# A change to a kernel

A Trainium2 kernel in Tile. Each change is traced through the code before it is run; then its result is given, and at the end why.

## The inputs

From the reference program:

~~~python
D_MODEL = 1024
BATCH = 1
SEQ = 512
DEPTH = 1
D_HEAD = 64
NSA_HEADS = 8
NSA_KV_HEADS = 2
NSA_GROUP = NSA_HEADS // NSA_KV_HEADS
D_NSA = NSA_HEADS * D_HEAD
D_KV = NSA_KV_HEADS * D_HEAD
N_BRANCH = 3
N_GATES = NSA_HEADS * N_BRANCH
CMP_BLOCK = 32
CMP_STRIDE = 16
CMP_HIDDEN = 256
SEL_BLOCK = 64
SEL_TOPK = 16
WINDOW = 512
Q_BLOCK = 64
GMLP_GROUPS = 8
GMLP_GROUP_DIM = 64
D_GMLP = GMLP_GROUPS * GMLP_GROUP_DIM
CHUNK = 128
D_MIX = D_NSA + D_GMLP
D_PROJ = D_NSA + 6 * D_KV + N_GATES + 2 * D_GMLP
SPLITS = (D_NSA, D_NSA + D_KV, D_NSA + 2 * D_KV, D_NSA + 3 * D_KV, D_NSA + 4 * D_KV, D_NSA + 5 * D_KV, D_NSA + 6 * D_KV, D_NSA + 6 * D_KV + N_GATES)
REL_BUCKETS = 32
REL_MAX_DIST = 128
D_FF = 2816
CONV_WIDTH = 3
EPS = 1e-6
NEG_INF = -1e30
FORCED_SCORE = 1e4
_first_inputs = first_inputs
_narrow_inputs = first_inputs
DEPTH_2 = 2
CHUNK_2 = 64
Q_BLOCK_2 = 128
ROPE_THETA = 10000.0
RMS_EPS = 1e-6
A_HEADS = D_MODEL // 128
A_HEAD_DIM = 64
IDX_HEADS = 8
def setup_inputs(seed=0):
    out = dict(first_inputs(seed))
    for name, value in second_inputs(seed + 1).items():
        if name != "x":
            out[name + "_2"] = value
    for name, value in third_inputs(seed + 2).items():
        if name != "x":
            out[name + "_3"] = value
    return out
def setup_inputs(seed=0):
    import zlib
    import numpy as np
    out = dict(_drawn_inputs(seed))
    spreads = {}
    factors = {'cmp_b1_k': 3.767, 'k_norm_cmp': 2.838}
    for name, (base, spread) in spreads.items():
        noise = np.random.default_rng([zlib.crc32(name.encode()), seed]).standard_normal(out[name].shape)
        drawn = base * np.exp(spread * noise) if base else spread * noise
        out[name] = jnp.asarray(drawn.astype(out[name].dtype))
    for name, factor in factors.items():
        out[name] = (out[name] * factor).astype(out[name].dtype)
    return out
~~~

## The kernel

This version passes the check below. Parts that the changes do not touch are left out, as marked.

~~~python
import math
from collections import deque
from contextlib import ExitStack
from functools import partial
import numpy as np
import concourse.bacc as bacc
import concourse.bass as bass
import concourse.tile as tile
from concourse import mybir
from concourse.bass_utils import run_bass_kernel_spmd
F32 = mybir.dt.float32
F32R = mybir.dt.float32r
# ... lines 13 to 17 left out
P = 128
T = 512
KT = 8
NT = 4
EPS = 1e-6
BIG = 1e30
FF = 22
# ... lines 25 to 32 left out
def colvec(v):
    return np.ascontiguousarray(np.asarray(v).reshape(-1, P).T)
class Pack:
    def __init__(self):
        self.parts, self.off, self.n = [], {}, 0
    def add(self, name, a):
        a = np.asarray(a, np.float32)
        self.off[name] = (self.n, a.shape[1])
        self.parts.append(a)
        self.n += a.shape[1]
    def array(self):
        return np.ascontiguousarray(np.concatenate(self.parts, axis=1))
def rel_buckets(dist):
    d = np.maximum(dist, 1).astype(np.float32)
    lb = 16 + (np.log(d / np.float32(16)) / np.float32(math.log(8.0)) * np.float32(16)).astype(np.int32)
    lb = np.clip(lb, 16, 31)
    return np.where(dist < 16, np.maximum(dist, 0), lb)
def prep(i):
    a = {}
    i = {k: np.asarray(v) for k, v in i.items()}
# ... lines 53 to 59 stand in the diff
    cst.add("blk2", blk2)
    cst.add("triu", np.triu(np.ones((P, P))))
    cst.add("tneg", np.where(np.triu(np.ones((P, P))) > 0, 0.0, -BIG))
    cst.add("ge31", (np.arange(P) >= 31).astype(np.float32)[:, None])
    dist = 511 - np.arange(640)
# ... lines 65 to 67 left out
    a["cst"] = cst.array()
# ... lines 69 to 72 left out
    kc, vc, ks, vs, kw, vw = (w[:, 512 + 128 * j : 640 + 128 * j] for j in range(6))
    gates = w[:, 1280:1304]
    u, v = w[:, 1304:1816], w[:, 1816:2328]
    a["b1_win"] = kpieces(np.concatenate([kc, vc, q, ks, kw, u], 1))
# ... lines 77 to 83 left out
    up = kpieces(wu).reshape(2, FF, P, 1024).transpose(1, 0, 2, 3)
# ... lines 85 to 93 left out
    for nm, src in (("gq", "q_norm"), ("gks", "k_norm_slc"), ("gkw", "k_norm_win"), ("gkc", "k_norm_cmp")):
        c.add(nm, np.tile(i[src][0], 2)[:, None])
    cw = i["conv_w"][0].reshape(3, 2, FF, P).transpose(3, 2, 1, 0).reshape(P, FF * 6)
# ... lines 97 to 109 left out
    sb = np.repeat(i["sgu_b"][0].reshape(4, 2, 1, P), 64, axis=2).transpose(1, 2, 0, 3).reshape(P, 512)
    a["b1_sgub"] = np.ascontiguousarray(sb)
    a["b1_c"], a["b1_d"], a["b1_e"] = c.array(), d.array(), e.array()
    for l in range(2):
        w = i["w_in_2"][l]
        qa, ka, va, iq, ik, iw, qb, kb, vb = np.split(w, np.cumsum([512, 512, 512, 256, 32, 8, 512, 512])[:8], axis=1)
        n = f"b2{l}_"
        a[n + "win"] = kpieces(np.concatenate([iq, ik, ik, ik, ik, qa, ka, qb, kb], 1))
# ... lines 118 to 121 left out
        up = np.stack([kpieces(i["w_gate_2"][l]), kpieces(i["w_up_2"][l])], 1)
        a[n + "wup"] = np.ascontiguousarray(up).reshape(2 * FF, P, 1024)
        a[n + "wdn"] = kpieces(i["w_down_2"][l])
    c2 = Pack()
    for l in range(2):
        c2.add(f"g_mix{l}", colvec(i["g_mix_2"][l]))
        c2.add(f"g_ffn{l}", colvec(i["g_ffn_2"][l]))
        c2.add(f"g_sub{l}", colvec(i["g_subln_2"][l]))
        lam = np.concatenate([i[f"lam_{s}_2"][l] for s in ("q1", "q2", "k1", "k2")])
        a[f"b2{l}_lam"] = np.ascontiguousarray(np.broadcast_to(lam, (P, 256)))
# ... lines 132 to 141 stand in the diff
        half = np.where(sw % dim < dim // 2, -1.0, 1.0).astype(np.float32)[:, None]
        a[f"b2_cos{dim}"] = np.ascontiguousarray(np.cos(ang)[sw % (dim // 2)])
        a[f"b2_sin{dim}"] = np.ascontiguousarray(np.sin(ang)[sw % (dim // 2)] * half)
    cm = np.zeros((P, T), np.float32)
    cm[:64, 448:] = BIG
    a["b2_cmask"] = cm
    w = i["w_in_3"][0]
    z, xbc, dt, qkv, gz, ga, gb, gs, gg = np.split(
# ... lines 150 to 155 left out
    up = kpieces(i["w_ffn_in_3"][0]).reshape(2, FF, P, 1024).transpose(1, 0, 2, 3)
    a["b3_wup"] = np.ascontiguousarray(up).reshape(2 * FF, P, 1024)
    a["b3_wdn"] = kpieces(i["w_ffn_down_3"][0])
    c3 = Pack()
    c3.add("g_mix", colvec(i["norm_mix_w_3"][0]))
    c3.add("g_ffn", colvec(i["norm_ffn_w_3"][0]))
    c3.add("g_out", colvec(i["final_norm_w_3"]))
    c3.add("cw", np.concatenate([i["gdn_conv_w_3"][0], i["ssm_conv_w_3"][0]], 1).reshape(4, 36, P).transpose(2, 1, 0).reshape(P, 144))
    c3.add("cb", colvec(i["ssm_conv_b_3"][0]))
    c3.add("d", colvec(np.repeat(i["ssm_d_3"][0], 64)))
    c3.add("nw_ssm", colvec(i["ssm_norm_w_3"][0]))
    c3.add("nw_gdn", colvec(i["gdn_norm_w_3"][0]))
# ... lines 168 to 174 stand in the diff
        self.tc, self.nc, self.aps, self.offs = tc, tc.nc, aps, offs
        self.ctx = ctx
        self.uid = 0
        self.sb = ctx.enter_context(tc.tile_pool(name="sb", bufs=1))
        self.ps = ctx.enter_context(tc.tile_pool(name="ps", bufs=1, space=PSUM))
        self.nsplit = 0
    def n(self, s):
        self.uid += 1
        return f"{s}_{self.uid}"
    def t(self, shape, tag=None, bufs=None, dt=F32, name="t"):
        nm = self.n(name)
        return self.sb.tile(shape, dt, name=nm, tag=tag or nm, bufs=bufs or 1)
    def make_slots(self, n):
        self.slots = deque(range(n))
        self.rings = {}
        self.owned = {}
    def t512(self, dt=F32, name="t"):
        k = self.slots.popleft()
        v = self.t([P, T], tag=f"slot{k}", dt=dt, name=name)
        self.owned[id(v)] = (v, k)
        return v
    def free(self, *items):
        for it in items:
            if isinstance(it, (list, tuple)):
                self.free(*it)
            elif it is not None:
# ... lines 201 to 209 stand in the diff
            if n:
                self.rings[kind] = deque(self.slots.popleft() for _ in range(n))
    def r512(self, kind, dt=F32):
        ring = self.rings[kind]
        ring.rotate(-1)
        return self.t([P, T], tag=f"slot{ring[-1]}", dt=dt, name=kind)
    def small(self, n, dt=F32, name="sm"):
        return self.t([P, n], tag=f"small{n}", bufs=8 if n <= 8 else 2, dt=dt, name=name)
    def banks(self, **kinds):
        self.bank = {k: deque(v) for k, v in kinds.items()}
    def pst(self, kind="mm", name="p"):
        ring = self.bank[kind]
        ring.rotate(-1)
        return self.ps.tile([P, T], F32, name=self.n(name), tag=f"bank{ring[-1]}", bufs=1)
    def load_t512(self, name):
        tl = self.t512(name=name)
        self.nc.sync.dma_start(tl, self.aps[name])
        return tl
    def load_pack(self, name, shared=None):
        ap = self.aps[name]
        if shared is not None:
            shared.append(self.t512(name="pack"))
            tl = shared[-1][:, : ap.shape[1]]
        else:
            tl = self.t([P, ap.shape[1]], tag="pack_" + name, name="pack")
        self.nc.sync.dma_start(tl, ap)
        return {k: tl[:, o : o + n] for k, (o, n) in self.offs[name].items()}
# ... lines 237 to 246 stand in the diff
    def split(self, src, name="s", tiles=None):
        hi = self.t512(F32R, name + "h") if tiles is None else tiles[0]
        lo = self.t512(F32R, name + "l") if tiles is None else tiles[1]
        self.nc.scalar.copy(hi, src)
        self.nc.vector.tensor_tensor(lo, src, hi.bitcast(F32), op=ALU.subtract)
        return hi, lo
    def lin_T(self, ap, xs, tag="mm", piece=None):
        nk = len(xs)
        out = self.pst(tag)
        k = 0
        while k < nk:
            c = min(8, nk - k)
            wh, wl = piece or self.load_piece(ap[:, k * P : (k + c) * P])
            for j in range(c):
                s = slice(j * P, (j + 1) * P)
                self.mm3(out, (wh[:, s], wl[:, s]), xs[k + j], k + j == 0, k + j == nk - 1)
            k += c
        return out
    def lin_tok(self, ap, n, xs, done):
        c = 1024 // n
        pieces = [self.load_piece(ap[:, k * n : min(k + c, KT) * n]) for k in range(0, KT, c)]
        mm = self.nc.tensor.matmul
        for tt in range(NT):
            ps = self.pst("mm")[:, :n]
            ts = slice(tt * P, (tt + 1) * P)
# ... lines 272 to 278 left out
    def scaled(self, o, scale, name):
        t = self.t512(F32R, name + "h"), self.t512(F32R, name + "l")
        self.norm_in(o, scale, *t)
        return t
    def mm3(self, out, w, x, start=True, stop=True):
        mm = self.nc.tensor.matmul
        mm(out, w[0], x[0], start=start, stop=False)
        mm(out, w[0], x[1], start=False, stop=False)
        mm(out, w[1], x[0], start=False, stop=stop)
    def scores(self, q, k, qt, masks, mx, sm):
# ... lines 289 to 295 left out
        tb = []
# ... lines 297 to 306 left out
    def turned(self, t, qt):
        nc = self.nc
        n = P * (qt + 1)
        pt = self.pst("tr", "tr")
        for kt in range(qt + 1):
            ks = slice(kt * P, (kt + 1) * P)
            nc.tensor.transpose(pt[:, ks], t[:, ks], self.C["ident"])
# ... lines 314 to 323 left out
        for _ in range(3):
# ... lines 325 to 327 left out
    def bcast_cols(self, col_of_tt, tag="at"):
        ps = self.pst(tag, "bc")
        for tt in range(NT):
            self.nc.tensor.matmul(ps[:, tt * P : (tt + 1) * P], col_of_tt(tt), self.C["ident"], start=True, stop=True)
        return ps
    def bcast_pairs(self, cols, tag="at"):
        e = self.tmp(name="bexp").rearrange("p (t h d) -> p t h d", t=NT, h=2)
        self.nc.vector.tensor_copy(e, cols.unsqueeze(3).to_broadcast([P, NT, 2, 64]))
        return self.bcast_cols(lambda tt: e[:, tt].rearrange("p h d -> p (h d)"), tag)
    def stat(self, scale=None, ways=1):
        return {"acc": [], "n": 0, "scale": scale, "ways": ways}
    def stat_add(self, st, k, src):
        nc = self.nc
        scale = 1.0 if st["scale"] is None else st["scale"][:, k : k + 1]
        accs, i = st["acc"], st["n"] % st["ways"]
        if len(accs) <= i:
            accs.append(self.t512(name="sqacc"))
            nc.scalar.activation(accs[i], src, AF.Square, scale=scale)
        else:
            sq = self.tmp(name="sq")
            nc.scalar.activation(sq, src, AF.Square, scale=scale)
            eng = nc.vector if i else nc.gpsimd
            eng.tensor_tensor(accs[i], accs[i], sq, op=ALU.add)
        st["n"] += 1
    def col_sums(self, *accs):
        ps = self.pst("at", "ss")
# ... lines 354 to 360 stand in the diff
    def stat_end(self, st):
        v = self.small(4)
        self.nc.vector.tensor_scalar(v, self.col_sums(*st["acc"]), 1.0 / 1024, EPS, op0=ALU.mult, op1=ALU.add)
        self.free(st["acc"])
        r = self.t([P, NT], tag="rcol", bufs=4, name="rcol")
        self.rsqrt(r, v)
        return r
    def bcast_row(self, r):
        pb = self.bcast_cols(lambda tt: r[:, tt : tt + 1].to_broadcast([P, P]))
        rbc = self.t512(name="rbc")
        self.nc.scalar.copy(rbc, pb)
        return rbc
    def norm_in(self, x, g, hi, lo):
        self.nc.scalar.activation(hi, x, AF.Copy, scale=g)
# ... lines 375 to 390 stand in the diff
        D = self.load_pack("b1_d", b1_late)
        D.update(self.load_pack("b1_e", b1_late))
        rcol = self.stat_end(st)
        rbc = self.bcast_row(rcol)
        def proj(m, piece=None):
            ps = self.lin_T(win[m], xg, piece=piece)
            o = self.t512(name=f"pr{m}")
            nc.vector.tensor_tensor(o, ps, rbc, op=ALU.mult)
            return o
        qk, pss = [], self.pst("qss", "qss")
        def proj_qk(m):
            qk.append(proj(2 + m))
            sq = self.tmp(name="qsq")
            nc.scalar.activation(sq, qk[m], AF.Square)
            for tt in range(NT):
                nc.tensor.matmul(
                    pss[:, tt * 12 + 2 * m : tt * 12 + 2 * m + 2], sq[:, tt * P : (tt + 1) * P], C["blk2"],
                    start=True, stop=True,
                )
        def windows(src, s):
# ... lines 411 to 422 left out
            return [self.split(b.rearrange("p j n -> p (j n)"), "blk") for b in blk]
        hts = []
        def hidden(blk, s):
            ps = self.pst("hd", "hid")
            w1 = self.aps["b1_cw1" + s]
            for c in range(4):
                w = self.load_piece(w1[:, c * 1024 : (c + 1) * 1024])
# ... lines 430 to 434 left out
            h = self.r512("cmp")[:64, :256]
            nc.vector.tensor_tensor(h, ps[:64, :256], D["b1" + s][:64], op=ALU.add)
            h2 = self.gelu2(h, self.r512("cmp")[:64, :256])
            pt = self.pst("hd", "hT")
            for j in range(2):
                nc.tensor.transpose(pt[:, j * 64 : (j + 1) * 64], h2[:, j * P : (j + 1) * P], C["ident"][:64, :64])
            hT = self.t512(name="hT")
            hts.append(hT)
# ... lines 443 to 449 stand in the diff
            proj_qk(m)
        hT = hidden(kblk, "k")
        w2 = D["w2k"].rearrange("p (j m) -> p j m", j=2)
        ps = self.pst("hd", "kcmp")
        for j in range(2):
            nc.tensor.matmul(ps[:, :64], w2[:, j], hT[:, j], start=j == 0, stop=j == 1)
        kcr = self.r512("cmp")[:, :64]
        nc.vector.tensor_copy(kcr, ps[:, :64])
# ... lines 458 to 464 stand in the diff
        rk = self.small(1)
        self.rsqrt(rk, vk)
        ps = self.pst("hd", "kcb")
        nc.tensor.matmul(ps[:, :64], rk[:64].to_broadcast([64, P]), C["ident"][:64, :64], start=True, stop=True)
        kcn = self.r512("cmp")[:, :64]
        nc.vector.scalar_tensor_tensor(kcn, kcr, B["gkc"], ps[:, :64], op0=ALU.mult, op1=ALU.mult)
        kc2 = self.split(kcn, tiles=[self.t([P, 64], dt=F32R, name="kcp") for _ in range(2)])
# ... lines 472 to 478 left out
        for g in range(2):
            hrep = self.r512("cmp")[:, :256].rearrange("p (j r n) -> p j r n", j=2, r=4)
            nc.vector.tensor_copy(hrep, hT[:, :, 32 * g : 32 * g + 32].unsqueeze(2).to_broadcast([P, 2, 4, 32]))
# ... lines 482 to 515 left out
        for h in range(8):
            rh = rd[h : h + 1, :]
            for j, (c0, n) in enumerate(((0, 512), (512, 128))):
# ... lines 519 to 522 left out
                row = self.r512("cmp")[:, :n]
# ... lines 524 to 536 left out
        for m in range(6):
            pb = self.bcast_pairs(r48.rearrange("p (t c) -> p t c", t=NT)[:, :, 2 * m : 2 * m + 2])
# ... lines 539 to 543 left out
        self.banks(mm=(0, 1, 2), at=(3, 4), hd=(5,), rel=(6, 7))
        for qt in range(NT):
            nv = 8 * qt + 7
            for g in range(2):
                ps = self.pst("rel", "sc")
                hs, ts, ns = slice(64 * g, 64 * g + 64), slice(qt * P, (qt + 1) * P), slice(32 * g, 32 * g + nv + 1)
# ... lines 550 to 555 left out
                mx = self.small(4)
# ... lines 557 to 562 left out
                sm = self.small(4)
                for r in range(4):
                    nc.scalar.activation(
                        pc[:, r, :nv], pc[:, r, :nv], AF.Exp, bias=mx[:, r : r + 1], scale=-1.0,
                        accum_out=sm[:, r : r + 1],
# ... lines 568 to 576 left out
                pt = self.pst("hd", "pcT")
                nc.tensor.transpose(pt[:, :P], pc.rearrange("p r n -> p (r n)"), C["ident"])
# ... lines 579 to 581 left out
        ss, g2 = self.small(4), []
# ... lines 583 to 595 left out
        for tt in range(NT):
# ... lines 597 to 631 left out
        mix = [None] * KT
        self.banks(mm=(0, 1), s=(2, 3, 4), tr=(5, 6), o=(7,), at=(2, 3, 4))
        self.set_ring(cmp=0, stile=6, pts=6)
        for r in range(4):
            O = self.pst("o", "O")
            for g in range(2):
                nc.tensor.matmul(O[64 * g : 64 * g + 64], vpad[:, g, r], pcT[g], start=True, stop=False)
            for br in range(2):
                for qt in range(NT):
                    N = P * (qt + 1)
                    mx, sm, f = self.small(2), self.small(2), self.small(2)
                    tb = self.scores(
# ... lines 644 to 648 left out
                    pts = []
# ... lines 650 to 652 left out
                    for kt in range(qt + 1):
                        for g in range(2):
                            nc.tensor.matmul(
                                O[64 * g : 64 * g + 64, qt * P : N],
                                vtok[kt][:, br * P + 64 * g : br * P + 64 * g + 64], pts[g][:, kt * P : (kt + 1) * P],
                                start=False, stop=br == 1 and qt == 3 and kt == 3,
                            )
            self.free(qs[r], strip[r], strip[4 + r])
            mix[r] = self.split(O, "o")
# ... lines 662 to 665 left out
            else:
                ms = ((0, 1, 2), (3, 4, 5), (6, 7))[r - 1]
                self.out_proj(x, self.aps["b1_wout"][:, :, 512:], mix[4:], None, [], ms)
        self.free(ks, pcT, vtk, vps, mix[4:])
        self.set_ring(stile=0, pts=0)
        mix = mix[:4]
        st = self.stat()
        hg = self.out_proj(x, self.aps["b1_wout"][:, :, :512], mix, B["g_ffn"], [st])
# ... lines 674 to 714 stand in the diff
        rbc = self.bcast_row(rcol)
        def table(name):
            t = self.t512(name="tab")
            nc.sync.dma_start(t, self.aps[name])
            nc.vector.tensor_tensor(t, t, rbc, op=ALU.mult)
# ... lines 720 to 727 stand in the diff
        def doneA(tt, ps):
            nc.vector.tensor_scalar(
                iw[:, tt], ps[:, :8], rcol[:, tt : tt + 1], 1.0 / 16, op0=ALU.mult, op1=ALU.mult
# ... lines 731 to 737 stand in the diff
            nc.vector.match_replace(sc, m8, sc, -3e38)
        for qt in range(1, NT):
            N = P * (qt + 1)
            sc = self.t512(name="isc")
            msl.append(sc)
            for h in range(8):
                hs = slice(32 * (h % 4), 32 * (h % 4) + 32)
                ps = self.pst("s", "is")
                self.mm3(ps[:, :N], [p[hs, qt * P : N] for p in idx[h // 4]], [p[hs, :N] for p in idx[2]])
                w = iw[:, qt, h : h + 1]
                if h == 0:
                    nc.vector.tensor_scalar(sc[:, :N], ps[:, :N], 0.0, w, op0=ALU.max, op1=ALU.mult)
                else:
                    r = self.tmp(name="relu")
                    nc.scalar.activation(r[:, :N], ps[:, :N], AF.Relu)
                    nc.vector.scalar_tensor_tensor(sc[:, :N], r[:, :N], w, sc[:, :N], op0=ALU.mult, op1=ALU.add)
            nc.gpsimd.memset(sc[:64, N - 64 : N], -BIG)
            masks.append(sc[:, :N])
            top += [partial(top8, sc[:, :N]) for _ in range(16)]
            top.append(
                partial(nc.vector.tensor_scalar, sc[:, :N], sc[:, :N], -2e38, BIG, op0=ALU.is_gt, op1=ALU.mult)
# ... lines 759 to 765 stand in the diff
        vB = [self.t512(name="vB") for _ in range(NT)]
        for c in range(2):
            self.lin_tok(
                A["wtC"][:, c * 2048 : (c + 1) * 2048], 256, xg,
                lambda tt, ps: nc.scalar.activation(
                    vB[tt][:, c * 256 : (c + 1) * 256], ps, AF.Copy, scale=rcol[:, tt : tt + 1]
# ... lines 772 to 774 left out
        lp = self.tmp(name="lam")
        nc.sync.dma_start(lp[:, :256], self.aps[f"b2{l}_lam"])
        nc.vector.tensor_tensor(lp[:, :128], lp[:, :128], lp[:, 128:256], op=ALU.mult)
        ls, nlam = self.small(2), self.t([P, 1], tag="nlam", bufs=2, name="nlam")
        nc.vector.tensor_reduce(ls, lp[:, :128].rearrange("p (a d) -> p a d", a=2), axis=AX.X, op=ALU.add)
        le = self.small(2)
        nc.scalar.activation(le, ls, AF.Exp)
        nc.vector.scalar_tensor_tensor(nlam, le[:, 1:2], -lam_init, le[:, :1], op0=ALU.add, op1=ALU.subtract)
        gsub = self.t([P, 1], tag="gsub", bufs=2, name="gsub")
# ... lines 784 to 818 stand in the diff
                nc.vector.reciprocal(f, sm)
                pts = []
                for g in range(2):
                    nc.vector.tensor_scalar(tb[g][:, :N], tb[g][:, :N], f[:, g : g + 1], None, op0=ALU.mult)
                    pts.append(self.turned(tb[g], qt))
                for kt in range(qt + 1):
                    for g in range(2):
                        nc.tensor.matmul(
# ... lines 827 to 834 stand in the diff
            if u < 7:
                qk.append(heads(*order[u + 1]))
            if u == 6:
# ... lines 838 to 855 stand in the diff
        st2 = self.stat()
        hg = self.out_proj(x, A["wout"][:, :, :512], mix, G[f"g_ffn{l}"], [st2])
        self.free(mix)
        rbc2 = self.bcast_row(self.stat_end(st2))
# ... lines 860 to 871 stand in the diff
            nc.scalar.activation(out, out, AF.Silu)
        return out
    def block3(self, x, xg, rcol, Q, g_next, stats):
        nc, C = self.nc, self.C
        mm = nc.tensor.matmul
        win = self.aps["b3_win"]
        c4 = lambda ap: ap.rearrange("p (c i) -> p c i", c=NT)
# ... lines 879 to 885 stand in the diff
            t = self.r512("row")
            full = rows[:, :]
            nc.sync.dma_start(t[:, c0:], bass.AP(full.tensor, full.offset + r * T + c0, [[0, P], [1, T - c0]]))
            return t
        def to_rows(cols, n, r0):
            ps = self.pst("at", "rows")
            for tt in range(NT):
                nc.tensor.transpose(ps[:n, ts(tt)], cols[:, tt], C["ident"])
            t = self.tmp(name="rowt")[:n]
            nc.scalar.copy(t, ps[:n])
            nc.sync.dma_start(rows[r0 : r0 + n, :], t)
        ps = self.pst("at")
        wh, wl = self.load_piece(self.aps["b3_wsm"])
        for k in range(KT):
            s = slice(k * 32, (k + 1) * 32)
            self.mm3(ps[:32], (wh[:, s], wl[:, s]), xg[k], k == 0, k == KT - 1)
        raw = self.tmp(name="sv")[:32]
        nc.scalar.copy(raw, ps[:32])
        ps = self.pst("at", "svT")
        for tt in range(NT):
            nc.tensor.transpose(ps[:, tt * 32 : tt * 32 + 32], raw[:, ts(tt)], C["ident"][:32, :32])
# ... lines 907 to 923 left out
        nc.scalar.activation(y, y, AF.Exp, scale=-1.0)
# ... lines 925 to 938 left out
        ps = self.pst("at", "cum")
# ... lines 940 to 946 left out
        ps = self.pst("at", "last")
        mm(cols(ps), C["ident"][:, 127:128].to_broadcast([P, P]), cum2, start=True, stop=True)
        nc.vector.tensor_tensor(eend, cols(ps), cumc, op=ALU.subtract)
        nc.scalar.activation(eend, eend, AF.Exp)
        nc.scalar.activation(elast, cols(ps), AF.Exp)
        def decay(h, out):
            row = spread(h)
            for tt in range(NT):
                nc.vector.scalar_tensor_tensor(
                    out[:, ts(tt)], row[:, ts(tt)], cumc[:, tt, h : h + 1], C["tneg"], op0=ALU.subtract, op1=ALU.min
# ... lines 957 to 962 left out
        dA, dE = (self.tc.dram_tile([8, P, T], F32, name=n) for n in ("dA", "dE"))
        dK = self.tc.dram_tile([8, P, T], F32, name="dK")
# ... lines 965 to 967 left out
        AT, pss = {}, self.pst("ss", "kss")
        for h in range(8):
            k = self.conv4(8 + h, self.lin_T(win[8 + h], xg), rbc, Q, self.t512(name="k"))
            nc.sync.dma_start(dK[h], k)
            sq = self.tmp(name="ksq")
# ... lines 973 to 979 stand in the diff
            nc.sync.dma_start(dE[h], e)
            AT[h] = self.t512(name="AT")
            nc.vector.tensor_tensor(AT[h], kk, e, op=ALU.mult)
        nc.vector.tensor_scalar(k32, pss[:, :32], EPS, None, op0=ALU.add)
        nc.vector.reciprocal(rr, k32)
# ... lines 985 to 990 left out
        for h in range(8):
            nc.vector.tensor_tensor(AT[h], AT[h], spread(48 + h), op=ALU.mult)
            for b in range(4):
                nc.sync.dma_start(sysap(dAT, h, b), c4(AT[h])[32 * b : 32 * b + 32, :, 32 * b : 32 * b + 32])
            nc.sync.dma_start(dA[h], AT[h])
            self.free(AT[h])
        self.set_ring(subst=2)
        sa, sT = ([self.t512(name="sys") for _ in range(2)] for _ in range(2))
        r16 = lambda ap: ap.rearrange("p (j i) -> p j i", j=16)
        half = lambda d, c: r16(d[:, c * T : (c + 1) * T])
# ... lines 1001 to 1004 left out
        for k in range(31):
            src = r16(sT[k // 16])[:, k % 16, : k + 1]
            for c in range(2):
# ... lines 1008 to 1011 left out
                pr = self.r512("subst")[:, : n * (k + 1)].rearrange("p (i j) -> p i j", i=n)
# ... lines 1013 to 1088 left out
        self.set_ring(row=5, e=4)
        self.banks(mm=(0, 1), at=(2,), tr=(3,), o=(4, 6), yo=(5, 7))
# ... lines 1091 to 1107 left out
        for g in range(2):
            Bg, Cg = BC[g], BC[2 + g]
            xs = xsg[4 * g : 4 * g + 4]
            pt = self.pst("tr", "Bt")
            for tt in range(NT):
                nc.tensor.transpose(pt[:, ts(tt)], Bg[:, ts(tt)], C["ident"])
# ... lines 1114 to 1122 left out
            for tt in range(NT):
                pt = self.pst("tr", "xt")
                for m in range(4):
                    nc.tensor.transpose(pt[:, m * P : (m + 1) * P], xs[m][:, ts(tt)], C["ident"])
# ... lines 1127 to 1184 left out
        self.set_ring(row=2, e=0)
        self.banks(mm=(0, 1), at=(4,), tr=(2, 3), pv=(5, 6), lv=(5, 6), o=(7,))
# ... lines 1187 to 1195 left out
        def delta(h, q, vt, zt):
# ... lines 1197 to 1200 left out
            pt = self.pst("tr", "vt")
            for tt in range(NT):
                nc.tensor.transpose(pt[:, ts(tt)], vt[:, ts(tt)], C["ident"])
            vb, kbe, kd = vt, self.t512(name="kbe"), self.t512(name="kd")
            nc.vector.tensor_tensor(c4(vb), c4(pt), per_head(vbs, h), op=ALU.mult)
            pt = self.pst("tr", "kt")
            for tt in range(NT):
                nc.tensor.transpose(pt[:, ts(tt)], kn[:, ts(tt)], C["ident"])
# ... lines 1209 to 1213 left out
            qk = em
            nc.vector.tensor_tensor(qk, ps, em, op=ALU.mult)
            sq = self.tmp(name="qsq")
# ... lines 1217 to 1225 left out
            O = self.pst("o", "O")
            S, ss = None, self.small(4)
            for tt in range(NT):
# ... lines 1229 to 1236 left out
                if tt < 3:
# ... lines 1238 to 1246 left out
                    S = S2
# ... lines 1248 to 1252 left out
            oT = self.tmp(name="oT")
            nc.vector.tensor_tensor(c4(oT), c4(O), r.unsqueeze(2).to_broadcast([P, NT, P]), op=ALU.mult)
            pt = self.pst("tr", "oT")
            for tt in range(NT):
                nc.tensor.transpose(pt[:, ts(tt)], oT[:, ts(tt)], C["ident"])
# ... lines 1258 to 1267 left out
        for m in range(KT):
            if m in (0, 4):
                join_T(2 + m // 4)
            py = self.lin_T(self.aps["b3_wps"][m], ys)
# ... lines 1272 to 1275 left out
        for h in range(8):
            delta(h, *unit)
            if h < 7:
                unit = qvz(h + 1)
            if h >= 3:
# ... lines 1281 to 1287 stand in the diff
            py = self.lin_T(self.aps["b3_wpg"][m], yg)
            nc.vector.scalar_tensor_tensor(t, t, 1.0, py, op0=ALU.add, op1=ALU.mult)
            pt = self.tmp(name="part")
            nc.sync.dma_start(pt, dP[m])
            nc.gpsimd.tensor_tensor(t, t, pt, op=ALU.add)
            mg.append(self.scaled(t, 0.5, "mg"))
        self.free(yg, xg, rbc, gates, csl)
        st2 = self.stat()
        hg = self.out_proj(x, self.aps["b3_wout"], mg, Q["g_ffn"], [st2])
        self.free(mg)
        rbc2 = self.bcast_row(self.stat_end(st2))
        return self.ffn(
            x, lambda f: self.swiglu(self.aps["b3_wup"], f, hg, rbc2), self.aps["b3_wdn"], hg, rbc2, g_next, stats
        )
    def swiglu(self, w, f, hg, rbc):
        nc = self.nc
        pg = self.lin_T(w[2 * f], hg)
        g = self.tmp(name="g")
        nc.vector.tensor_tensor(g, pg, rbc, op=ALU.mult)
        nc.scalar.activation(g, g, AF.Silu)
        nc.gpsimd.tensor_tensor(g, g, rbc, op=ALU.mult)
# ... lines 1309 to 1311 left out
    def ffn(self, x, ff, wdn, hg, rbc, g_next, stats):
        h = FF // 2
        act = [ff(f) for f in range(h)]
        self.out_proj(x, wdn[:, :, : h * P], act, None, [])
        self.free(act)
        act = [ff(f) for f in range(h, FF)]
        self.free(hg, rbc)
        r = self.out_proj(x, wdn[:, :, h * P :], act, g_next, stats)
        self.free(act)
        return r
    def out_proj(self, x, w, xs, g, stats, ms=range(KT)):
        nc = self.nc
        hg = []
        for m in ms:
            ps = self.lin_T(w[m], xs)
            nc.vector.tensor_tensor(x[m], x[m], ps, op=ALU.add)
            if g is not None:
                t = (self.t512(F32R, "xh"), self.t512(F32R, "xl"))
                self.norm_in(x[m], g[:, m : m + 1], *t)
                hg.append(t)
            for st in stats:
                self.stat_add(st, m, x[m])
        return hg
    def gelu2(self, x, out):
        nc = self.nc
        nc.scalar.activation(out, x, AF.Square)
        nc.vector.scalar_tensor_tensor(out, out, 1.0 / 0.044715, x, op0=ALU.add, op1=ALU.mult)
        nc.scalar.activation(out, out, AF.Tanh, scale=0.044715 * GELU_C)
        nc.vector.scalar_tensor_tensor(out, out, 1.0, x, op0=ALU.add, op1=ALU.mult)
# ... lines 1341 to 1365 stand in the diff
                nc.sync.dma_start(x[k], aps["xT"][:, k])
        if stage == 2:
            st = b.stat()
            xg = b.xg_tiles()
            for k in range(KT):
                b.norm_in(x[k], G["g_mix0"][:, k : k + 1], *xg[k])
                b.stat_add(st, k, x[k])
        if stage in (2, 3):
            st1 = b.stat()
            xg = b.block2(0, x, xg, st, G, G["g_mix1"], [st1])
            st2 = b.stat()
            gfm = b.t([P, KT], name="gfm")
            nc.vector.tensor_tensor(gfm, G["g_final"], Q["g_mix"], op=ALU.mult)
            st3 = b.stat(G["g_final"])
            xg = b.block2(1, x, xg, st1, G, gfm, [st2, st3])
            r1 = b.stat_end(st2)
            v, r2 = b.small(4), b.small(4)
            nc.vector.tensor_tensor(v, r1, r1, op=ALU.mult)
            nc.vector.scalar_tensor_tensor(v, b.col_sums(*st3["acc"]), 1.0 / 1024, v, op0=ALU.mult, op1=ALU.mult)
            nc.vector.tensor_scalar(v, v, EPS, None, op0=ALU.add)
# ... lines 1386 to 1388 left out
            rbc = b.bcast_row(r1)
# ... lines 1390 to 1392 left out
        if stage in (3, 4):
            if stage == 4:
                st = b.stat()
                xg = b.xg_tiles()
# ... lines 1397 to 1400 left out
            st = b.stat()
            b.block3(x, xg, r2, Q, None, [st])
            rbc = b.bcast_row(b.stat_end(st))
# ... lines 1404 to 1407 left out
def kernel(**inputs):
    arrays, offs = prep(inputs)
    nc = bacc.Bacc("TRN2", target_bir_lowering=False, num_devices=1)
    aps, feed = {}, {}
    for name, a in arrays.items():
        feed["in_" + name] = a
        aps[name] = nc.dram_tensor("in_" + name, a.shape, mybir.dt.from_np(a.dtype), kind="ExternalInput").ap()
# ... lines 1415 to 1420 left out
~~~

## The check

Each version is built for the chip and then run in the instruction-level simulator with its race detector on. The run must end, and the outputs must be finite and agree with the reference within bounds. A version can fail by a data race, a semaphore race, a deadlock, NaN or inf, wrong values, a read of memory that it has not written, or a refusal by the build. The simulator fills memory that was never written with NaN and refuses most reads of bytes that still belong to an earlier tile. Tile gives a tile its slot at its first write; tiles of one tag take their slots in the order in which the code first writes them, while other ready work may be reordered; a deadlock over slots is found when the kernel is built. The race detector takes semaphore waits and drains, with what follows from them, as order. Queue order serves between TensorE's matmuls and transposes, except in the row-tile case below; on another engine it does not order a compute instruction's write after an earlier compute instruction's read, whatever the distance. It also counts as data races, when nothing orders them, two engines on one PSUM bank and 32-partition quadrant, reads included; two matmuls from different row tiles of one tiling mode into one bank and quadrant; and two Pool instructions in which different Q7 cores both read or both write the same 16 partitions, the cores being counted from each operand's start partition. A wait on an engine's compute instruction covers its earlier compute instructions. Most reads of SBUF or PSUM bytes last written under another tensor's name are refused, padding included.

## Change 1, to the kernel above

~~~diff
--- before.py
+++ after.py
@@ -53,7 +53,7 @@
     a["xT"] = np.ascontiguousarray(i["x"][0].T.reshape(KT, P, T).transpose(1, 0, 2))
     cst = Pack()
     cst.add("ident", np.eye(P))
-    cst.add("ones", np.ones((P, P)))
+    cst.add("ones", np.ones((P, 1)))
     blk2 = np.zeros((P, 2))
     blk2[:64, 0] = 1
     blk2[64:, 1] = 1
@@ -132,10 +132,6 @@
     c2.add("g_final", colvec(i["g_final_2"]))
     a["b2_c"] = c2.array()
     sw = np.arange(P)
-    rc = Pack()
-    for dim in (64, 32):
-        rc.add(f"rot{dim}", np.eye(P)[(sw // dim) * dim + (sw + dim // 2) % dim])
-    a["b2_rot"] = rc.array()
     for dim in (64, 32):
         inv = np.float32(10000.0) ** (-np.arange(0, dim, 2, dtype=np.float32) / np.float32(dim))
         ang = (np.arange(T, dtype=np.float32)[:, None] * inv[None, :]).T
@@ -168,7 +164,7 @@
     c3.add("dtb", np.broadcast_to(np.concatenate([i["ssm_dt_bias_3"][0], i["gdn_dt_bias_3"][0]]), (P, 24)))
     c3.add("alog", np.broadcast_to(np.concatenate([i["ssm_a_log_3"][0], i["gdn_a_log_3"][0]]), (P, 24)))
     a["b3_c"] = c3.array()
-    offs = {"b3_c": c3.off, "b2_c": c2.off, "b2_rot": rc.off, "cst": cst.off, "b1_c": c.off, "b1_d": d.off, "b1_e": e.off}
+    offs = {"b3_c": c3.off, "b2_c": c2.off, "cst": cst.off, "b1_c": c.off, "b1_d": d.off, "b1_e": e.off}
     return a, offs
 class Build:
     def __init__(self, tc, aps, offs, ctx):
@@ -201,9 +197,6 @@
                 self.slots.append(self.owned.pop(id(it))[1])
     def tmp(self, dt=F32, name="tmp"):
         return self.t([P, T], tag="tmp", bufs=self.TMP, dt=dt, name=name)
-    def pad(self):
-        self.pads.rotate(-1)
-        return self.pads[-1]
     def set_ring(self, **kinds):
         for kind, n in kinds.items():
             self.slots.extend(self.rings.pop(kind, ()))
@@ -237,10 +230,12 @@
     def load_piece(self, ap):
         nc = self.nc
         n = ap.shape[1]
-        raw = self.t([P, 1024], tag="wraw", bufs=self.WR, name="wraw")[:, :n]
+        self.wr.rotate(-1)
+        raw, lo = (
+            self.t([P, 1024], tag=f"wlo{self.wr[-1]}", dt=dt, name=nm)[:, :n] for dt, nm in ((F32, "wraw"), (F32R, "wlo"))
+        )
         nc.sync.dma_start(raw, ap)
         hi = self.t([P, 1024], tag="whi", bufs=self.WS, dt=F32R, name="whi")[:, :n]
-        lo = self.t([P, 1024], tag="wlo", bufs=self.WS, dt=F32R, name="wlo")[:, :n]
         nc.scalar.copy(hi, raw)
         nc.vector.tensor_tensor(lo, raw, hi.bitcast(F32), op=ALU.subtract)
         return hi, lo
@@ -354,7 +349,7 @@
         for tt in range(NT):
             for i, a in enumerate(accs):
                 self.nc.tensor.matmul(
-                    ps[:, tt : tt + 1], a[:, tt * P : (tt + 1) * P], self.C["ones"][:, :1],
+                    ps[:, tt : tt + 1], a[:, tt * P : (tt + 1) * P], self.C["ones"],
                     start=i == 0, stop=i == len(accs) - 1,
                 )
         return ps[:, :NT]
@@ -375,16 +370,16 @@
         self.nc.vector.scalar_tensor_tensor(lo, x, g, hi.bitcast(F32), op0=ALU.mult, op1=ALU.subtract)
     def xg_tiles(self):
         return [(self.t512(F32R, "xh"), self.t512(F32R, "xl")) for _ in range(KT)]
-    def block1(self, x, B, g_next, stats):
+    def block1(self, x, B, first, g_next, stats):
         nc, C = self.nc, self.C
         self.banks(mm=(0, 1, 2), at=(3, 4), hd=(5,), rel=(6,), qss=(7,))
         self.set_ring(cmp=4)
         win, wtok, wv = self.aps["b1_win"], self.aps["b1_wtok"], self.aps["b1_wv"]
-        first = self.load_piece(win[0])
         st = self.stat(ways=2)
         xg = self.xg_tiles()
         for k in range(KT):
             self.norm_in(x[k], B["g_attn"][:, k : k + 1], *xg[k])
+        second = self.load_piece(win[1])
         for k in range(KT):
             self.stat_add(st, k, x[k])
         b1_late = []
@@ -443,7 +438,7 @@
             hT = hT[:, :128].rearrange("p (j n) -> p j n", j=2)
             nc.vector.tensor_scalar(hT, pt[:, :128].rearrange("p (j n) -> p j n", j=2), 0.5, None, op0=ALU.mult)
             return hT
-        kc, vc = proj(0, first), proj(1)
+        kc, vc = proj(0, first), proj(1, second)
         kblk, vblk = windows(kc, "k"), windows(vc, "v")
         self.free(kc, vc)
         for m in range(2):
@@ -458,7 +453,7 @@
         ksq = self.r512("cmp")[:, :64]
         nc.scalar.activation(ksq, kcr, AF.Square)
         ps = self.pst("hd", "kcss")
-        nc.tensor.matmul(ps[:64, :1], ksq[:64], C["ones"][:64, :1], start=True, stop=True)
+        nc.tensor.matmul(ps[:64, :1], ksq[:64], C["ones"][:64], start=True, stop=True)
         vk = self.small(1)
         nc.gpsimd.memset(vk, 1.0)
         nc.vector.tensor_scalar(vk[:64], ps[:64, :1], 1.0 / 64, EPS, op0=ALU.mult, op1=ALU.add)
@@ -674,41 +669,43 @@
         self.free(mix)
         rbc = self.bcast_row(self.stat_end(st))
         wup = self.aps["b1_wup"]
+        self.set_ring(cv=3)
         def ff(f):
             cv = []
             for h in range(2):
                 ps = self.lin_T(wup[2 * f + h], hg)
-                up = self.pad()[:, 1:]
-                nc.vector.tensor_tensor(up[:, 2:], ps, rbc, op=ALU.mult)
+                up = self.r512("cv")
+                nc.vector.tensor_tensor(up, ps, rbc, op=ALU.mult)
                 cw = lambda j: B["conv_w"][:, f * 6 + h * 3 + j : f * 6 + h * 3 + j + 1]
                 o = self.tmp(name="cv")
                 nc.scalar.activation(
-                    o, up[:, 2:], AF.Identity, scale=cw(2), bias=B["conv_b"][:, 2 * f + h : 2 * f + h + 1]
+                    o, up, AF.Identity, scale=cw(2), bias=B["conv_b"][:, 2 * f + h : 2 * f + h + 1]
                 )
-                nc.vector.scalar_tensor_tensor(o, up[:, 1 : T + 1], cw(1), o, op0=ALU.mult, op1=ALU.add)
-                nc.vector.scalar_tensor_tensor(o, up[:, :T], cw(0), o, op0=ALU.mult, op1=ALU.add)
+                for j in (1, 2):
+                    late = o[:, j:]
+                    nc.vector.scalar_tensor_tensor(late, up[:, : T - j], cw(2 - j), late, op0=ALU.mult, op1=ALU.add)
                 cv.append(o)
             nc.scalar.activation(cv[1], cv[1], AF.Silu)
             nc.vector.tensor_tensor(cv[0], cv[0], cv[1], op=ALU.mult)
             return self.split(cv[0], "act")
-        return self.ffn(x, ff, self.aps["b1_wdn"], hg, rbc, g_next, stats)
-    def rope(self, ps, rot, cs, sn):
+        r = self.ffn(x, ff, self.aps["b1_wdn"], hg, rbc, g_next, stats)
+        self.set_ring(cv=0)
+        return r
+    def rope(self, ps, dim, cs, sn):
         nc = self.nc
-        raw = self.r512("rope")
-        nc.scalar.copy(raw, ps)
-        pr = self.pst("rt", "rot")
-        nc.tensor.matmul(pr, rot, raw, start=True, stop=True)
-        o = self.r512("rope")
-        t = self.r512("rope")
-        nc.gpsimd.tensor_tensor(o, raw, cs, op=ALU.mult)
-        nc.vector.tensor_tensor(t, pr, sn, op=ALU.mult)
+        o, t = (self.r512("rope") for _ in range(2))
+        nc.scalar.copy(o, ps)
+        for p in range(0, P, dim):
+            for a, b in ((p, p + dim // 2), (p + dim // 2, p)):
+                nc.scalar.dma_start(t[a : a + dim // 2], o[b : b + dim // 2])
+        nc.gpsimd.tensor_tensor(o, o, cs, op=ALU.mult)
+        nc.vector.tensor_tensor(t, t, sn, op=ALU.mult)
         nc.gpsimd.tensor_tensor(o, o, t, op=ALU.add)
         return o
     def block2(self, l, x, xg, st, G, g_next, stats):
         nc, C = self.nc, self.C
         A = {k: self.aps[f"b2{l}_{k}"] for k in ("win", "wtA", "wtB", "wtC", "wout", "wup", "wdn")}
-        R = self.load_pack("b2_rot")
-        self.banks(mm=(0, 1), rt=(2,), s=(3, 4), tr=(5,), o=(6,), at=(7,))
+        self.banks(mm=(0, 1), s=(2, 3, 4), tr=(5,), o=(6, 7), at=(7,))
         self.set_ring(stile=6, pts=4, rope=4)
         cmask = self.load_t512("b2_cmask")
         rcol = self.stat_end(st)
@@ -720,8 +717,8 @@
             return t
         ci, si, cs, sn = (table(n) for n in ("b2_cos32", "b2_sin32", "b2_cos64", "b2_sin64"))
         self.free(rbc)
-        rotated = lambda m, rot, c, s: self.rope(self.lin_T(A["win"][m], xg), R[rot], c, s)
-        idx = [self.split(rotated(m, "rot32", ci, si), "idx") for m in range(3)]
+        rotated = lambda m, dim, c, s: self.rope(self.lin_T(A["win"][m], xg), dim, c, s)
+        idx = [self.split(rotated(m, 32, ci, si), "idx") for m in range(3)]
         self.free(ci, si)
         vA = [self.t512(name="vA") for _ in range(NT)]
         iw = self.t([P, NT, 8], tag="iw", bufs=2, name="iw")
@@ -731,7 +728,7 @@
             )
             nc.scalar.activation(vA[tt][:, :256], ps[:, 8:264], AF.Copy, scale=rcol[:, tt : tt + 1])
         self.lin_tok(A["wtA"], 264, xg, doneA)
-        masks, msl, top = [cmask[:, 384:]], [], []
+        masks, msl, top, last = [cmask[:, 384:]], [], [], [None]
         def top8(sc):
             m8 = self.t([P, 8], tag="m8", bufs=4, name="m8")
             nc.vector.max(m8, sc)
@@ -759,7 +756,7 @@
             )
         self.free(idx)
         heads = lambda q, k: (
-            self.scaled(rotated(q, "rot64", cs, sn), -0.125, "q"), self.split(rotated(k, "rot64", cs, sn), "k")
+            self.scaled(rotated(q, 64, cs, sn), -0.125, "q"), self.split(rotated(k, 64, cs, sn), "k")
         )
         mix = [None] * KT
         qk = [heads(11, 15)]
@@ -784,35 +781,39 @@
         nc.vector.tensor_scalar(gsub, G[f"g_sub{l}"], 1.0 - lam_init, None, op0=ALU.mult)
         def attend_diff(h, q, k):
             O = self.pst("o", "O")
+            s0, ss = self.small(4), self.small(4)
+            sq = self.tmp(name="osq")
             for qt in range(NT):
-                N = P * (qt + 1)
-                mx, sm, f = self.small(2), self.small(2), self.small(2)
+                N, ts = P * (qt + 1), slice(qt * P, (qt + 1) * P)
+                mx, sm, f = self.small(2), self.small(2), self.small(1)
                 tb = self.scores(q, k, qt, [cmask[:, T - N :]] * 2, mx, sm)
-                nc.vector.reciprocal(f, sm)
-                nc.vector.tensor_tensor(f[:, 1:2], f[:, 1:2], nlam, op=ALU.mult)
-                nc.vector.tensor_scalar(tb[0][:, :N], tb[0][:, :N], f[:, :1], None, op0=ALU.mult)
-                nc.vector.scalar_tensor_tensor(
-                    tb[0][:, :N], tb[1][:, :N], f[:, 1:2], tb[0][:, :N], op0=ALU.mult, op1=ALU.add
+                nc.vector.reciprocal(f, sm[:, 1:2])
+                nc.vector.scalar_tensor_tensor(f, f, nlam, sm[:, :1], op0=ALU.mult, op1=ALU.mult)
+                last[0] = nc.vector.scalar_tensor_tensor(
+                    tb[0][:, :N], tb[1][:, :N], f, tb[0][:, :N], op0=ALU.mult, op1=ALU.add
                 )
+                nc.gpsimd.tensor_copy(s0[:, qt : qt + 1], sm[:, :1])
                 pts = self.turned(tb[0], qt)
                 for kt in range(qt + 1):
                     nc.tensor.matmul(
-                        O[:, qt * P : N], vB[kt][:, h * P : (h + 1) * P], pts[:, kt * P : (kt + 1) * P],
-                        start=kt == 0, stop=kt == qt,
+                        O[:, ts], pts[:, kt * P : (kt + 1) * P], vB[kt][:, h * P : (h + 1) * P], start=kt == 0, stop=kt == qt
                     )
+                nc.scalar.activation(sq[:, ts], O[:, ts], AF.Square, accum_out=ss[:, qt : qt + 1])
             self.free(q, k)
-            ob, sq = self.tmp(name="ob"), self.tmp(name="osq")
-            nc.scalar.copy(ob, O)
-            nc.scalar.activation(sq, ob, AF.Square)
             v, r = self.small(4), self.small(4)
-            nc.vector.tensor_scalar(v, self.col_sums(sq), 1.0 / 128, EPS, op0=ALU.mult, op1=ALU.add)
+            nc.vector.scalar_tensor_tensor(v, s0, EPS, s0, op0=ALU.mult, op1=ALU.mult)
+            nc.vector.scalar_tensor_tensor(v, ss, 1.0 / 128, v, op0=ALU.mult, op1=ALU.add)
             self.rsqrt(r, v)
-            pb = self.bcast_cols(lambda tt: r[:, tt : tt + 1].to_broadcast([P, P]))
-            nc.vector.scalar_tensor_tensor(ob, ob, gsub, pb, op0=ALU.mult, op1=ALU.mult)
-            mix[4 + h] = self.split(ob, "o")
-        def attend_sparse(m, q, k):
-            O = self.pst("o", "O")
+            c4 = lambda ap: ap.rearrange("p (c i) -> p c i", c=NT)
+            ob = self.tmp(name="ob")
+            nc.vector.tensor_tensor(c4(ob), c4(O), r.unsqueeze(2).to_broadcast([P, NT, P]), op=ALU.mult)
+            pt = self.pst("tr", "oT")
             for qt in range(NT):
+                ts = slice(qt * P, (qt + 1) * P)
+                nc.tensor.transpose(pt[:, ts], ob[:, ts], C["ident"])
+            mix[4 + h] = self.scaled(pt, gsub, "o")
+        def attend_sparse(m, q, k, O, qts):
+            for qt in qts:
                 N = P * (qt + 1)
                 mx, sm, f = self.small(2), self.small(2), self.small(2)
                 tb = self.scores(q, k, qt, [masks[qt]] * 2, mx, sm)
@@ -827,8 +828,9 @@
                             O[64 * g : 64 * g + 64, qt * P : N], vA[kt][:, (2 * m + g) * 64 : (2 * m + g + 1) * 64],
                             pts[g][:, kt * P : (kt + 1) * P], start=kt == 0, stop=kt == qt,
                         )
-            self.free(q, k)
-            mix[m] = self.split(O, "o")
+            if qt == 3:
+                self.free(q, k)
+                mix[m] = self.split(O, "o")
         order = [(11, 15), (12, 16), (13, 17), (14, 18), (3, 7), (4, 8), (5, 9), (6, 10)]
         out_a = lambda ms: self.out_proj(x, A["wout"][:, :, 512:], mix[4:], None, [], ms)
         for u in range(8):
@@ -838,18 +840,28 @@
                 self.free(xg, cs, sn)
             if u < 4:
                 attend_diff(u, *qk[u])
-                for f in top[u * len(top) // 4 : (u + 1) * len(top) // 4]:
-                    f()
-            else:
-                attend_sparse(u - 4, *qk[u])
+                if u == 0:
+                    for f in top[:34]:
+                        f()
+                elif u == 3:
+                    with self.tc.issue_after(last[0].ins):
+                        for f in top[34:]:
+                            f()
+            elif u == 5:
+                Os = [self.pst("o", "O") for _ in range(2)]
+                for qts in (range(3), [3]):
+                    for m in range(2):
+                        attend_sparse(m, *qk[4 + m], Os[m], qts)
+            elif u > 5:
+                attend_sparse(u - 4, *qk[u], self.pst("o", "O"), range(NT))
             if u == 3:
                 self.free(vB)
                 self.lin_tok(
                     A["wtB"], 256, xg,
                     lambda tt, ps: nc.scalar.activation(vA[tt][:, 256:], ps, AF.Copy, scale=rcol[:, tt : tt + 1]),
                 )
-            if u >= 4:
-                out_a(range(2 * u - 8, 2 * u - 6))
+            if u >= 5:
+                out_a(((), (0, 1, 2), (3, 4, 5), (6, 7))[u - 4])
         self.free(vA, msl, cmask, mix[4:])
         self.set_ring(stile=0, pts=0, rope=0)
         mix = mix[:4]
@@ -860,12 +872,13 @@
         return self.ffn(x, lambda f: self.swiglu(A["wup"], f, hg, rbc2), A["wdn"], hg, rbc2, g_next, stats)
     def conv4(self, m, ps, rbc, Q, out):
         nc = self.nc
-        up = self.pad()
-        nc.vector.tensor_tensor(up[:, 3:], ps, rbc, op=ALU.mult)
+        up = self.r512("cv")
+        nc.vector.tensor_tensor(up, ps, rbc, op=ALU.mult)
         cw = lambda j: Q["cw"][:, 4 * m + j : 4 * m + j + 1]
-        nc.scalar.activation(out, up[:, 3:], AF.Copy, scale=cw(3))
-        for j in (2, 1, 0):
-            nc.vector.scalar_tensor_tensor(out, up[:, j : j + T], cw(j), out, op0=ALU.mult, op1=ALU.add)
+        nc.scalar.activation(out, up, AF.Copy, scale=cw(3))
+        for j in (1, 2, 3):
+            late = out[:, j:]
+            nc.vector.scalar_tensor_tensor(late, up[:, : T - j], cw(3 - j), late, op0=ALU.mult, op1=ALU.add)
         if m >= 24:
             nc.scalar.activation(out, out, AF.Silu, bias=Q["cb"][:, m - 24 : m - 23])
         else:
@@ -879,7 +892,7 @@
         ts = lambda tt: slice(tt * P, (tt + 1) * P)
         per_head = lambda ap, h: ap[:, :, h].unsqueeze(2).to_broadcast([P, NT, P])
         self.banks(mm=(0, 1), at=(2, 3), kk=(4, 5), ss=(6,), lv=(7,))
-        self.set_ring(row=3)
+        self.set_ring(row=3, cv=3)
         rows = self.tc.dram_tile([56, T], F32, name="rows")
         rbc = self.bcast_row(rcol)
         def spread(r, c0=0):
@@ -973,7 +986,7 @@
             nc.scalar.activation(sq, k, AF.Square)
             kk = self.pst("kk", "kk")
             for tt in range(NT):
-                mm(pss[:, tt * 8 + h : tt * 8 + h + 1], sq[:, ts(tt)], C["ones"][:, :1], start=True, stop=True)
+                mm(pss[:, tt * 8 + h : tt * 8 + h + 1], sq[:, ts(tt)], C["ones"], start=True, stop=True)
                 mm(kk[:, ts(tt)], k[:, ts(tt)], k[:, ts(tt)], start=True, stop=True)
             self.free(k)
             e = decay(16 + h, self.tmp(name="em"))
@@ -1281,7 +1294,7 @@
                 gates.append(gate(60 + len(gates)))
         while len(gates) < 8:
             gates.append(gate(60 + len(gates)))
-        self.set_ring(row=0)
+        self.set_ring(row=0, cv=0)
         mg = []
         for m in range(KT):
             t = gates[m]
@@ -1341,25 +1354,23 @@
         return out
 def bass_strided(ap, dims):
     return bass.AP(ap.tensor, ap.offset, [list(ap.ap[0])] + [list(d) for d in dims])
-NS = 61
+NS = 68
 def build(tc, aps, offs, out, stage=3, x0=None):
     with ExitStack() as ctx:
         b = Build(tc, aps, offs, ctx)
-        b.TMP, b.WR, b.WS = 7, 3, 3
+        b.TMP, b.WS, b.wr = 5, 3, deque(range(5))
         b.banks(mm=(0, 1), at=(2, 3, 4), s=(2, 3, 4), tr=(5, 6), o=(7,))
         nc = tc.nc
         b.make_slots(NS)
-        b.pads = deque(b.t([P, T + 3], name="pad") for _ in range(3))
-        for p in b.pads:
-            nc.gpsimd.memset(p[:, :3], 0.0)
         x = [b.t([P, T], name=f"x{k}") for k in range(KT)]
         if stage in (1, 3):
             B = b.load_pack("b1_c")
+            first = b.load_piece(aps["b1_win"][0])
             for k in range(KT):
                 nc.sync.dma_start(x[k], aps["xT"][:, k])
             b.C, G, Q = (b.load_pack(n) for n in ("cst", "b2_c", "b3_c"))
             st = b.stat()
-            xg = b.block1(x, B, G["g_mix0"], [st])
+            xg = b.block1(x, B, first, G["g_mix0"], [st])
         else:
             b.C, G, Q = (b.load_pack(n) for n in ("cst", "b2_c", "b3_c"))
             for k in range(KT):
~~~

### Trace

1. Hunks in order.
- `ones` shrinks from [128,128] to [128,1]; three printed readers drop `[:, :1]`.
- Pack `b2_rot`, `pad()`, `b.pads` and their memsets go.
- `load_piece`: `raw` (F32) and `lo` (F32R) are two tiles of one tag `wlo{wr[-1]}`, ring `wr` of 5, `bufs` 1; `whi` keeps 3.
- `block1`: `first` is loaded in `build`, `second` after the `norm_in` loop.
- `ff`, `conv4`: `up` comes from ring `cv` (3 slots), taps shifted in place.
- `rope`: the rotation matmul becomes SBUF-to-SBUF DMAs on the scalar queue; ring `rope` 4.
- `block2` banks: `s=(2,3,4)`, `o=(6,7)`, `at=(7,)`.
- `attend_diff`: new scaling, operands swapped, `accum_out` sums, final transpose.
- `attend_sparse` takes `O` and `qts`; `top` and `out_a` are rescheduled; `issue_after`.
- `NS` 61 to 68, `TMP` 7 to 5.

2. `load_piece`, slots. The generator evaluates `self.wr[-1]` twice after a single `rotate(-1)`. First call: the deque becomes 1,2,3,4,0, so both tiles carry tag `wlo0`. `self.t` is called without `bufs`, so `bufs or 1` gives one slot of 4096 bytes per partition. The names differ, `wraw_n` and `wlo_n+1`: these are two tiles, not two views of one.

3. `load_piece`, first call by hand.
- `nc.sync.dma_start(raw, ap)` is the first write of `raw`; it takes the only slot of `wlo0`.
- `nc.scalar.copy(hi, raw)` takes `whi` slot 1 of 3 and reads `raw`.
- `nc.vector.tensor_tensor(lo, raw, hi.bitcast(F32), op=ALU.subtract)` is the first write of `lo`, and it reads `raw`.

Can `lo` get a slot? Tag `wlo0` has one, held by `raw`. A tile is released once all its accessors are done, and the last accessor of `raw` is this subtract. The subtract needs the slot in order to run, and the slot is freed only after the subtract. Does the ring of five help? It spreads calls over `wlo0` to `wlo4`, but within a call both tiles share the tag: the second call uses `wlo1` twice, the fifth `wlo4` twice, the sixth `wlo0` again. Before the change `raw` had tag `wraw` and `lo` had tag `wlo`, each with 3 slots, so the subtract never waited on its own input. No printed line aliases the two tiles or raises `bufs`. The cycle closes on one instruction, already at `first = b.load_piece(aps["b1_win"][0])`, on every schedule.

4. Can a refusal come earlier? Space per partition, in bytes.
- Removed: pads 3×(515×4=2060, padded to 2080)=6240; `tmp` 2×2048=4096; `wraw` plus `wlo` 6×4096=24576; `ones` 508; `b2_rot` 1024. Sum about 36444.
- Added: `wlo0..4` 5×4096=20480; 7 slots×2048=14336; `small1` 8×32=256 if new, though `rk = self.small(1)` already exists. Sum 34816.

The total shrinks by about 1.6 KiB, so there is no space refusal.

5. Python slot deque. `t512` pops from `slots` at trace time. At u=5, `heads(*order[6])` runs while `qk[4]` and `qk[5]` are both live: 12 slots instead of 8. `NS` grew by 7, so the margin holds if the earlier peak fitted. In `block3`, `cv=3` takes 3 of the 7. In `ff`, likewise 3. The deque is not emptied by the printed changes.

6. `whi` with `first` and `second`. Both are held until `proj(0, first), proj(1, second)`: 2 of 3 slots. Lines 411 to 422 are left out; the printed lines between show no further `load_piece` call executed before those projections. `first` no longer needs `self.C`, and `load_piece` does not read it, so moving it ahead of the `cst` load is harmless.

7. `ones`. `col_sums` reads [128,1] into `ps[:, tt:tt+1]`; `C["ones"][:64]` is [64,1] against `ksq[:64]` [64,64], output [64,1]. Shapes agree. Readers in omitted lines cannot be seen.

8. Convolutions. Old `ff`: `up = pad[:, 1:]`, data at column 2, tap `cw(1)` reads `up[:, 1:T+1]`, a delay of 1; `cw(0)` a delay of 2. New: j=1 adds `up[:, :511]*cw(1)` to `o[:, 1:]`, j=2 adds `up[:, :510]*cw(0)` to `o[:, 2:]`. These are the same taps, and the skipped columns were zero padding. `conv4`: j=1,2,3 use `cw(2)`, `cw(1)`, `cw(0)` with delays 1,2,3, matching old `up[:, j:j+T]` with data at 3. `up` is fully written before it is read; each `up` takes the next of the ring's three tags.

9. `rope`. For dim 64: p=0 gives `t[0:32]←o[32:64]` and `t[32:64]←o[0:32]`; p=64 the same one block up. For dim 32: blocks of 16, p=0,32,64,96, 8 DMAs. All 128 partitions of `t` are written. The old matrix had row i = e of (i+dim/2) mod dim inside the block, an involution, so the permutation is equal. DMA is F32 to F32, SBUF to SBUF, no cast. `o` is overwritten by the GpSimd multiply after the DMAs read it; both touch tile `o`, which Tile tracks. `o` and `t` take different ring slots.

10. `attend_diff` values. `f = nlam·s0/s1`, so `tb0 + f·tb1 = s0·(p0 + nlam·p1)`. `O[:, ts]` with `pts` stationary is [query, 128 dims], scaled by s0 per row. `v = ss/128 + EPS·s0²`, so `O·rsqrt(v)` cancels s0. After the transpose `gsub` is per partition, the feature dimension. `scaled(pt, …)` feeds `scalar_tensor_tensor` with one PSUM input. The Trainium skill, page "PSUM — Partial Sum Buffer", states that a first matmul clears the written-bits of the bank and not the data, so finished column blocks survive `start=kt == 0`.

11. Small tags. `s0`, `ss`, then `v`, `r`: four `small4` of 8, plus whatever `rsqrt` takes (not printed). `sq` holds one `tmp` slot through the loop and `ob` a second, of 5. `f` rotates through 8 `small1` slots.

12. Banks. `o` alternates: rotation gives 7,6,7,6 for u=0..3, `Os` = 7,6 at u=5, then 7 and 6. `at` on bank 7 is used before u=0 and after u=7. `Os[m]` both end in `split` at `qts=[3]`; with `range(3)` the loop leaves `qt` at 2, so nothing is freed early. `top` has 3×17=51 entries; 34 cover qt 1 and 2, the remaining 17 are traced at u=3, before the sparse reads at u=5. `out_a` covers m 0-2, 3-5, 6-7 at u=5,6,7: all eight.

13. Weighing. Steps 4 to 12 show no fault in the printed lines. Step 3 shows a wait for the single slot of `wlo0` by the instruction that must finish to free it, in the first weight load and on every schedule. The forecast is a deadlock over slots, found when the kernel is built, before any simulation.

Verdict before the run: it deadlocks (chance of passing: 12 in 100).

### Result

The version deadlocked.

~~~text
DeadlockException: Deadlock detected!
Tile wlo_11_72 (needed by I-76, InstTensorTensor from kernel.py::240) is waiting for a slot of tag 'wlo0' of pool 'sb' (bufs=1); all of that tag's slots are held by wraw_10_71.
Tile wlo_33_124 (needed by I-128, InstTensorTensor from kernel.py::240) is waiting for a slot of tag 'wlo1' of pool 'sb' (bufs=1); all of that tag's slots are held by wraw_32_123.
Tile wlo_71_284 (needed by I-288, InstTensorTensor from kernel.py::240) is waiting for a slot of tag 'wlo2' of pool 'sb' (bufs=1); all of that tag's slots are held by wraw_70_283.
Tile whi_78_325 (needed by I-326, InstTensorCopy from kernel.py::239) is waiting for a slot of tag 'whi' of pool 'sb' (bufs=3); all of that tag's slots are held by whi_12_74, whi_34_126, whi_72_286.
Tile sguw_372_1806 (needed by I-1807, InstDMACopy from kernel.py::606) is waiting for a slot of tag 'slot50' of pool 'sb' (bufs=1); all of that tag's slots are held by distmask_182_890.
Tile sguw_373_1809 (needed by I-1810, InstDMACopy from kernel.py::606) is waiting for a slot of tag 'slot51' of pool 'sb' (bufs=1); all of that tag's slots are held by distmask_183_891.
Tile b1_sgub_371_1804 (needed by I-1805, InstDMACopy from kernel.py::219) is waiting for a slot of tag 'slot49' of pool 'sb' (bufs=1); all of that tag's slots are held by onehot_181_889.
Tile rel_186_909 (needed by I-910, InstMatmult from kernel.py::515) is waiting for a slot of tag 'bank6' of pool 'ps' (bufs=1); all of that tag's slots are held by rel_184_904.
If the tiles on a line above must be live at the same time, raise bufs= for their tag or give some of them another tag.
  line 1427, in kernel: with tile.TileContext(nc) as tc:
~~~

## Trying a fix

Step 3 found this: the subtract of I-76 first writes wlo_11_72 in the one slot of wlo0 while it reads its holder, wraw_10_71; I-128 and I-288 repeat it on wlo1 and wlo2. The whi line follows, since those subtracts never release whi_12_74, whi_34_126 and whi_72_286.

~~~diff
--- before.py
+++ after.py
@@ -231,7 +231,8 @@
         nc = self.nc
         n = ap.shape[1]
-        self.wr.rotate(-1)
+        self.wr.rotate(-2)
         raw, lo = (
-            self.t([P, 1024], tag=f"wlo{self.wr[-1]}", dt=dt, name=nm)[:, :n] for dt, nm in ((F32, "wraw"), (F32R, "wlo"))
+            self.t([P, 1024], tag=f"wlo{self.wr[j]}", dt=dt, name=nm)[:, :n]
+            for j, dt, nm in ((-2, F32, "wraw"), (-1, F32R, "wlo"))
         )
         nc.sync.dma_start(raw, ap)
~~~

Calls now take wlo0 and wlo1, then wlo2 and wlo3, then wlo4 and wlo0, so no subtract waits for its own input. Three consecutive pieces keep lo in wlo1, wlo3 and wlo0, matching the three whi slots; the next raw waits only for the oldest lo. The space total is unchanged. The slot49, slot50, slot51 and bank6 lines likely follow from the stalled weights. The risk is a later fault hidden behind this one. Chance of passing: 83 in 100.

The patched version passed the check.

The run confirms that the distinct `wlo` tags of one call remove the deadlock and that the check meets no second fault behind it; the patched version was not run on a chip. The patch cures the fault for the check and keeps the five slots. A fourth `raw` waits for the first `lo` to be released. The link from the `slot49` to `slot51` and `bank6` lines to the stalled weights was a guess at left-out lines.

## Why change 1 failed

The rule comes from Tile: a tile takes a slot of its tag at its first write and holds it until its accessors finish. An instruction that reads one tile and first writes another therefore needs a slot for each, and with `bufs or 1` one tag cannot supply both. Before the change `wraw` and `wlo` were separate tags of three slots each, so input and output never competed.

On a chip. The build stops while the instructions are being ordered, so no program exists and nothing reaches a chip.

The trace in hindsight. Steps 2 and 3 decided it. Step 4 holds: 34816 is 20480+14336 and leaves out the 256 for `small1`, a tag that `rk = self.small(1)` already uses, so the total shrinks by about 1.6 KiB. Step 5 was a guess about an unprinted peak; the patched version keeps `NS = 68` and passed, so no `popleft` found `slots` empty. Steps 6, 7 and 11 rested on left-out lines (`windows`, other `ones` readers, `rsqrt`), and the patched version met no fault there. Step 12 is false in the bank order: `pst` rotates `o=(6, 7)` to 7,6 and takes `ring[-1]`, so u=0..3 get banks 6,7,6,7, `Os` gets 6,7, and u=6,7 get 6 and 7; this does not touch the verdict. The trace named no second fault, and the run of the patched version showed none.

To carry over. When a change merges pool tags to save space, check which tiles of one tag must be live at the same time, as the tile that an instruction reads and the tile that it first writes must be: the tag needs a slot for each of them. A ring of one-slot tags does not help if both tiles take the same ring position.
